# A change to a kernel

A Trainium2 kernel in Tile. Each change is traced through the code before it is run; then its result is given, and at the end why.

## The inputs

From the reference program:

~~~python
D_MODEL = 1024
BATCH = 1
SEQ = 256
DEPTH = 1
N_MIXERS = 3
N_LAYERS_A = len(range(0, DEPTH, N_MIXERS))
N_LAYERS_B = len(range(1, DEPTH, N_MIXERS))
N_LAYERS_C = len(range(2, DEPTH, N_MIXERS))
DEEPNORM_ALPHA = (2.0 * DEPTH) ** 0.25
DEEPNORM_BETA = (8.0 * DEPTH) ** -0.25
LN_EPS = 1e-5
A_HEADS = 8
A_HEAD_DIM = D_MODEL // A_HEADS
MOBA_BLOCK = 256
MOBA_TOPK = 3
MOBA_Q_CHUNK = 16
REL_BUCKETS = 32
REL_MAX_DIST = 128
B_GROUPS = 8
B_WIDTH = 2 * D_MODEL
B_CHUNK = 128
C_HEADS = 4
C_KEY_DIM = D_MODEL // 2
C_VAL_DIM = D_MODEL
C_DK = C_KEY_DIM // C_HEADS
C_DV = C_VAL_DIM // C_HEADS
C_GATE_RANK = 16
C_GATE_NORMALIZER = 16.0
C_CHUNK = 64
C_IN_WIDTH = 2 * C_KEY_DIM + 2 * C_VAL_DIM + C_GATE_RANK
N_EXPERTS = 32
TOP_K = 4
D_EXPERT = D_MODEL
SWIGLU_LIMIT = 7.0
SWIGLU_ALPHA = 1.702
MOE_ROW_BLOCK = 128
MIX_WIDTH = D_MODEL
HGRN_WIDTH = MIX_WIDTH // 2
HGRN_HEADS = 4
HGRN_HEAD_DIM = HGRN_WIDTH // HGRN_HEADS
CONV_WIDTH = MIX_WIDTH - HGRN_WIDTH
CONV_K = 3
def setup_inputs(seed=0):
    out = dict(first_inputs(seed))
    for name, value in second_inputs(seed + 1).items():
        if name != "x":
            out[name + "_2"] = value
    return out
def setup_inputs(seed=0):
    import zlib
    import numpy as np
    out = dict(_drawn_inputs(seed))
    spreads = {}
    factors = {'moe_b_gate_up': 8.0, 'moe_b_down': 7.851, 'hgrn_norm_g_2': 2.713}
    for name, (base, spread) in spreads.items():
        noise = np.random.default_rng([zlib.crc32(name.encode()), seed]).standard_normal(out[name].shape)
        drawn = base * np.exp(spread * noise) if base else spread * noise
        out[name] = __import__('jax').numpy.asarray(drawn.astype(out[name].dtype))
    for name, factor in factors.items():
        out[name] = (out[name] * factor).astype(out[name].dtype)
    return out
~~~

## The kernel

This version passes the check below. Parts that the changes do not touch are left out, as marked.

~~~python
import math
from contextlib import ExitStack
import numpy as np
import concourse.bass as bass
import concourse.tile as tile
from concourse import mybir
from concourse._compat import with_exitstack
F32 = mybir.dt.float32
F32R = mybir.dt.float32r
I32 = mybir.dt.int32
U32 = mybir.dt.uint32
U8 = mybir.dt.uint8
# ... lines 13 to 16 left out
PSUM = bass.MemoryType.PSUM
DRAM = bass.MemoryType.DRAM
P = 128
D = 1024
T = 256
NT = T // P
KT = D // P
NH = 8
NE = 32
TOPK = 4
FF = 1024
CAP = 64
NB = 2
# ... lines 30 to 69 left out
def block_kernel(ctx: ExitStack, tc: tile.TileContext, a: dict, out: bass.AP, dbg=None):
# ... lines 71 to 76 left out
    const = ctx.enter_context(tc.tile_pool(name="const", bufs=1))
    wa = ctx.enter_context(tc.tile_pool(name="wa", bufs=SLOTS_A))
    pools = {}
    dram = ctx.enter_context(tc.tile_pool(name="dram", bufs=1, space=DRAM))
# ... lines 81 to 88 left out
    def load_rows(t, w, r0, n):
        cols = w.shape[1]
# ... lines 91 to 113 left out
    for e in range(NE + 1):
        gu = [(("gu", e, c), load_rows, (w_gu[e], c * 256, 2)) for c in range(4) if e < NE]
        dn = [(("dn", e - 1, c), load_rows, (w_dn[e - 1], c * 512, 4)) for c in range(2) if e > 0]
        loads += dn + gu if e == OVF_AT else gu + dn
# ... lines 118 to 128 left out
    tiles = {}
# ... lines 130 to 150 left out
    hpool = mid.enter_context(tc.tile_pool(name="hpool", bufs=1))
    h1 = hpool.tile([P, NT, D], F32, name="h1")
    G = hpool.tile([P, NT, NE], F32, name="G")
    sel = hpool.tile([P, NT, NE], F32, name="sel")
    R = hpool.tile([P, NT, NE], F32, name="R")
# ... lines 156 to 158 left out
    oh4 = [hpool.tile([P, TOPK, NE], F32, name=f"oh4{tt}") for tt in range(NT)]
# ... lines 160 to 163 left out
    for tt in range(NT):
# ... lines 165 to 173 left out
    wr = const.tile([P, KT, NE], F32, name="wr")
    br = const.tile([1, NE], F32, name="br")
    bgu = const.tile([96, 2 * FF], BF16, name="bgu")
    selb = const.tile([96, NE], BF16, name="selb")
# ... lines 178 to 184 left out
    R_LNG, R_LNB, R_PMIX, R_PFFN, R_NMIX, R_NFFN = (0, 1), (2, 3), 4, 5, 6, 7
# ... lines 186 to 211 left out
    with ExitStack() as c1:
        p1 = c1.enter_context(tc.tile_pool(name="p1", bufs=1))
        ps = c1.enter_context(tc.tile_pool(name="ps1", bufs=1, space=PSUM))
# ... lines 215 to 268 left out
        for tt in range(NT):
            for g in range(2):
                pt = ps.tile([P, 4, P], F32, name="xtp", tag="v", bufs=2)
                for j in range(4):
                    kt = 4 * g + j
                    nc.tensor.transpose(pt[:, j, :], xtok[:, tt, kt * P:(kt + 1) * P], ident)
                dh = xTh[:, 4 * g:4 * g + 4, tt * P:(tt + 1) * P]
                nc.scalar.copy(dh, pt)
                V.tensor_sub(xTl[:, 4 * g:4 * g + 4, tt * P:(tt + 1) * P], pt, f32(dh))
        def turn_bias():
            for g in range(NH // 2):
                pb = ps.tile([P, 512], F32, name="pbr", tag="qk", bufs=2)
                hs = slice(2 * g, 2 * g + 2)
                mm(pb, rev, brev[:, hs, :].rearrange("p h c -> p (h c)"), start=True, stop=True)
                V.tensor_copy(bias[:, hs, :].rearrange("p h c -> p (h c)"), pb)
# ... lines 284 to 290 left out
        def split(pool, piece, shape, tag=None):
            if tag:
                both = pool.tile([P, 2] + shape, F32R, name="hilo", tag=tag)
                hi, lo = both[:, 0], both[:, 1]
            else:
                hi = pool.tile([P] + shape, F32R, name="hi", tag="hi", bufs=3)
                lo = pool.tile([P] + shape, F32R, name="lo", tag="lo", bufs=3)
# ... lines 298 to 314 left out
        def attend(h, qT, kT):
            hl = h % 4
            S = ps.tile([P, 512], F32, name="S", tag="s")
            mm(S[:, 0:256], qT[:, hl, P:T], kT[:, hl, :], start=True, stop=True)
            mm(S[:, 256:384], qT[:, hl, 0:P], kT[:, hl, 0:P], start=True, stop=True)
# ... lines 320 to 333 left out
            pt = ps.tile([P, 512], F32, name="pT", tag="pt")
            nc.tensor.transpose(pt[:, 0:P], L[:, 256:384], ident)
            nc.tensor.transpose(pt[:, P:2 * P], L[:, 0:P], ident)
            nc.tensor.transpose(pt[:, 2 * P:3 * P], L[:, P:2 * P], ident)
            nc.scalar.copy(pT, pt[:, 0:384])
            o = ps.tile([P, 512], F32, name="oT", tag="o")
            sl = slice(hl * P, (hl + 1) * P)
# ... lines 341 to 344 left out
        for g in range(2):
            qkT = []
            for s in range(2):
                w = weight(("qkv", s, g), 2 if g == s == 0 else 5)
                w = w.rearrange("p (k c) -> p k c", c=512)
                for m in range(4):
                    pq = ps.tile([P, T], F32, name="pq", tag="qk", bufs=2)
                    proj_ch(p1, w, m, xTh, xTl, pq)
                    if m == 0:
                        qkT.append(p1.tile([P, 4, T], F32, name="qkT", tag="qkT", bufs=2))
                    nc.scalar.copy(qkT[s][:, m, :], pq)
# ... lines 356 to 359 left out
            pv = [ps.tile([P, 512], F32, name=f"pv{i}", tag="v", bufs=2) for i in range(NT)]
            proj_tok(p1, w, xTh, xTl, pv)
            for tt in range(NT):
                V.tensor_copy(vt[:, tt, :], pv[tt])
# ... lines 364 to 366 left out
        in_order.enter_context(tc.manual_schedule(engines={ET.SP}))
        lnr = []
        for k in range(4):
            pr = ps.tile([P, 512], F32, name="lnr", tag=("m", "s", "pt", "o")[k])
            bcast_row(pr, (R_LNG, R_LNB)[k // 2][0], k % 2)
            lnr.append(pr)
        wo = [weight(("ao", g), 0).rearrange("p (k c) -> p k c", c=D) for g in range(2)]
        pump(first_moe + 4)
        acc = [[ps.tile([P, 512], F32, name=f"ao{tt}{j}", tag=("v", "qk")[tt], bufs=2)
# ... lines 376 to 378 left out
        def out_proj(kt, hi, lo, tt, h, first, last):
            sl = slice(tt * P, (tt + 1) * P)
            mm3(acc[tt][h], oTh[:, kt, sl], oTl[:, kt, sl], hi[:, halves(h)], lo[:, halves(h)],
                first, last)
        def stats(tt):
            st = p1.tile([P, 2, 6], F32, name="lnst", tag="lnst", bufs=2)
            mv = p1.tile([P, 4], F32, name="lnmv", tag="lnmv", bufs=2)
            for h in range(2):
                u = h1[:, tt, halves(h)]
                V.scalar_tensor_tensor(u, xtok[:, tt, halves(h)], ALPHA, acc[tt][h],
# ... lines 389 to 412 left out
        def turn(tt, hT, g):
            pt = ps.tile([P, 4, P], F32, name="htp", tag="v", bufs=2)
            for j in range(4):
                kt = 4 * g + j
                nc.tensor.transpose(pt[:, j, :], h1[:, tt, kt * P:(kt + 1) * P], ident)
            nc.scalar.copy(hT[:, 4 * g:4 * g + 4, :], pt)
        def logits(hT):
            lg = ps.tile([P, NE], F32, name="lg", tag="qk", bufs=2)
# ... lines 421 to 424 left out
        def choose(tt, lg):
            lgs = p1.tile([P, NE], F32, name="lgs", tag="lgs", bufs=2)
# ... lines 427 to 434 left out
            V.tensor_tensor(oh4[tt], iota[:, None, 0:NE].to_broadcast([P, TOPK, NE]),
                            tf[:, 0:TOPK, None].to_broadcast([P, TOPK, NE]), op=OP.is_equal)
# ... lines 437 to 443 left out
        rest = {}
        for kt in range(SHARED, KT):
            rest[kt] = split(p1, wo[kt // 4][:, kt % 4, :], [D], {3: "xTh", 4: "xTl"}.get(kt))
        for h in range(2):
            for kt in range(SHARED, KT):
                out_proj(kt, *rest[kt], 0, h, False, kt == KT - 1)
        for h in range(2):
            for kt in reversed(range(SHARED, KT)):
                out_proj(kt, *rest[kt], 1, h, False, kt == SHARED)
        in_order.enter_context(tc.manual_schedule(engines={ET.PE, ET.DVE, ET.Activation}))
        s0, s1 = stats(0), stats(1)
        next(s0), next(s0), next(s0)
        n0 = scaled(0, next(s0))
        next(n0), next(n0), next(s1), next(s1), next(s1)
        hT = [p1.tile([P, KT, P], F32, name="hT", tag="qkT", bufs=2) for _ in range(NT)]
        turn(0, hT[0], 0)
        turn(0, hT[0], 1)
        n1 = scaled(1, next(s1))
        lg0 = logits(hT[0])
        next(n1)
        turn(1, hT[1], 0)
        next(n1)
        turn(1, hT[1], 1)
        lg1 = logits(hT[1])
        choose(0, lg0)
        pp = ps.tile([P, NT, NE], F32, name="pp", tag="m")
        mm(pp[:, 0, :], tri, sel[:, 0, :], start=True, stop=True)
        V.scalar_tensor_tensor(R[:, 0, :], pp[:, 0, :], 1.0, sel[:, 0, :], op0=OP.add, op1=OP.mult)
        choose(1, lg1)
        mm(pp[:, 1, :], ones, sel[:, 0, :], start=True, stop=False)
        mm(pp[:, 1, :], tri, sel[:, 1, :], start=False, stop=True)
# ... lines 475 to 494 stand in the diff
            V.tensor_scalar(cnt, cnt, float(CAP), float(NE), op0=OP.is_gt, op1=OP.mult)
            V.tensor_copy(cnti, cnt)
            for tt in range(NT):
                nm = p2.tile([P, 2], F32, name="nm", tag="nm", bufs=2)
                V.tensor_scalar(nm[:, 0:1], top[tt][:, 0:1], -1.0, None, op0=OP.mult)
                g4 = p2.tile([P, TOPK], F32, name="g4", tag="g4", bufs=2)
                act(g4, top[tt][:, 0:TOPK], AF.Exp, bias=nm[:, 0:1], scale=1.0,
                    accum_out=nm[:, 1:2])
                V.reciprocal(nm[:, 1:2], nm[:, 1:2])
                V.tensor_scalar(g4, g4, nm[:, 1:2], None, op0=OP.mult)
                V.tensor_tensor(oh4[tt], oh4[tt], g4[:, :, None].to_broadcast([P, TOPK, NE]),
                                op=OP.mult)
                V.tensor_reduce(G[:, tt, :], oh4[tt].rearrange("p k e -> p e k"), axis=AX.X,
                                op=OP.add)
        def forget_bounds():
            V.tensor_sub(lb, prm[:, 0, 20:24], prm[:, 0, 20:24])
            act(lb, lb, AF.Exp)
            sm = p2.tile([P, 4], F32, name="sm", tag="g4", bufs=2)
            V.reciprocal(sm, lb)
            V.tensor_mul(sm, sm, lb)
            V.tensor_sub(lb, sm, sm)
# ... lines 516 to 529 stand in the diff
        batches = {}
        AHEAD = SLOTS_A + len(IN_B) - 1
        def make_batch(b):
            oh = p2.tile([P, NT, NB, CAP], F32, name="oh", tag="oh", bufs=2)
            es = slice(b * NB, (b + 1) * NB)
            for tt in range(NT):
                V.tensor_tensor(oh[:, tt], iota[:, None, 1:CAP + 1].to_broadcast([P, NB, CAP]),
# ... lines 537 to 543 stand in the diff
                        mm(pg[:, j, :], h1[:, tt, kt * P:(kt + 1) * P],
                           oh[:, tt].rearrange("p e s -> p (e s)"),
                           start=(tt == 0), stop=(tt == NT - 1))
                (nc.scalar.copy if kk else V.tensor_copy)(xs[:, 4 * kk:4 * kk + 4, :], pg)
            batches[b] = [xs, oh]
        def weigh_batch(b):
            xs, oh = batches[b]
            wt = p2.tile([P, NT, NB, CAP], F32, name="wt", tag="wt")
            es = slice(b * NB, (b + 1) * NB)
# ... lines 553 to 559 stand in the diff
            wT = p2.tile([P, T], F32, name="wT", tag="wT", bufs=2)
            V.tensor_copy(wT, pw)
            batches[b] = [xs, wT]
        def swiglu(dst, pg, pu):
            gt = p2.tile([P, 512], F32, name="sw_g", tag="sw_g")
            V.tensor_scalar(gt, pg, LIMIT, None, op0=OP.min)
            act(dst, gt, AF.Sigmoid, scale=SW_ALPHA)
            V.tensor_mul(gt, gt, dst)
            V.tensor_scalar(dst, pu, LIMIT, -LIMIT, op0=OP.min, op1=OP.max)
            V.scalar_tensor_tensor(dst, dst, 1.0, gt, op0=OP.add, op1=OP.mult)
# ... lines 570 to 577 stand in the diff
                    c0 = q * FF + h * 512
                    mm(dst[h * CAP:(h + 1) * CAP, :], sel_e, bgu[:, c0:c0 + 512],
                       start=True, stop=False)
            for c in range(4):
                w = weight(("gu", e, c), AHEAD).rearrange("p (k c) -> p k c", c=2 * FF)
                for k in range(2):
                    kt = 2 * c + k
                    for q, dst in ((0, pg), (1, pu)):
                        for h in range(2):
                            c0 = q * FF + h * 512
                            mm(dst[h * CAP:(h + 1) * CAP, :], xs[:, kt, col:col + CAP],
                               w[:, k, c0:c0 + 512], start=False, stop=(kt == KT - 1))
            at = p2.tile([P, 512], F32, name="at", tag="act")
# ... lines 591 to 597 stand in the diff
            nc.any.tensor_copy(aT, pt)
# ... lines 599 to 605 stand in the diff
                    lhs = aT[:, k, c * CAP:(c + 1) * CAP]
                    for h in range(2):
                        mm(pd[h * CAP:(h + 1) * CAP, :], lhs, w[:, k, h * 512:(h + 1) * 512],
                           start=(c == 0 and k == 0), stop=(c == 1 and k == 3))
            if e % 2 == 0:
                ys_pair[e // 2] = p2.tile([P, 2, 512], F32, name="ys", tag="ys")
            ys = ys_pair[e // 2]
            o = (e % 2) * CAP
            for h in range(2):
                (nc.scalar.copy if h else V.tensor_copy)(
                    ys[o:o + CAP, h, :], pd[h * CAP:(h + 1) * CAP, :])
        def combine(lhs, ys, last=False):
# ... lines 618 to 624 stand in the diff
                        V.bn_stats(st2[:, tt, h, :], y[:, tt, cs])
        def overflow():
            n = nc.values_load(cnti[0:1, 0:1], min_val=0, max_val=NE)
            with tc.If(n > 0), tc.For_i(0, n, 1) as e:
                for g in range(2):
                    s0 = CAP + g * P
                    oh = p2.tile([P, NT, P], F32, name="ooh", tag="oh", bufs=2)
                    wt = p2.tile([P, NT, P], F32, name="owt", tag="wt")
                    for tt in range(NT):
                        V.tensor_scalar(oh[:, tt], iota, R[:, tt, bass.ds(e, 1)], float(-s0 - 1),
                                        op0=OP.subtract, op1=OP.is_equal)
                        V.tensor_scalar(wt[:, tt], oh[:, tt], G[:, tt, bass.ds(e, 1)], None,
# ... lines 637 to 655 stand in the diff
                    sel_e = col.to_broadcast([96, P])
                    for q in range(2):
                        for h in range(2):
                            c0 = q * FF + h * 512
                            mm(acc[q][h], sel_e, bgu[:, c0:c0 + 512], start=True, stop=False)
                    for kt in range(KT):
                        for q in range(2):
                            w = p2.tile([P, FF], F32, name="ow", tag="ys")
                            nc.sync.dma_start(
                                w, w_gu[bass.ds(e, 1), kt * P:(kt + 1) * P, q * FF:(q + 1) * FF]
                                .rearrange("o p c -> p (o c)"))
                            for h in range(2):
                                mm(acc[q][h], xs[:, kt, :], w[:, h * 512:(h + 1) * 512],
                                   start=False, stop=(kt == KT - 1))
                    aT = []
                    for h in range(2):
# ... lines 672 to 678 stand in the diff
                        nc.sync.dma_start(w, w_dn[bass.ds(e, 1), kt * P:(kt + 1) * P, :]
                                          .rearrange("o p c -> p (o c)"))
                        for h in range(2):
                            mm(pd[h], aT[kt // 4][:, kt % 4, :], w[:, h * 512:(h + 1) * 512],
                               start=(kt == 0), stop=(kt == KT - 1))
                    ys = xs_tile("oys", [2, 512])
                    for h in range(2):
                        V.tensor_copy(ys[:, h, :], pd[h])
                    combine(wT, ys)
        prev = None
        def finish(e, aT):
            down(e, aT)
            if e % 2 == 1:
                combine(batches.pop(e // NB)[1], ys_pair.pop(e // 2), e == NE - 1)
        make_batch(0)
        in_order.close()
        gates()
        forget_bounds()
        weigh_batch(0)
        for e in range(NE):
            if e == OVF_AT:
                finish(*prev)
                prev = None
                pump(order[("gu", e, 0)] + AHEAD + 1)
                overflow()
                tc.no_sync_barrier()
                make_batch(e // NB)
                weigh_batch(e // NB)
            at = gate_up(e)
            if e == 0:
                start_y()
            if e % NB == NB - 1 and e + 1 < NE and e + 1 != OVF_AT:
                make_batch(e // NB + 1)
                weigh_batch(e // NB + 1)
            if prev is not None:
                finish(*prev)
            prev = (e, transpose_act(at))
        finish(*prev)
    if "y" in dbg:
        nc.sync.dma_start(dbg["y"].rearrange("(n p) d -> p n d", p=P), y)
    mid.close()
    with ExitStack() as c3:
        p3 = c3.enter_context(tc.tile_pool(name="p3", bufs=1, reuse_waits="tile"))
        def pcol(i):
            return prm[:, 0, i:i + 1]
        def fconv(j, tile_):
            if j == 0:
                return prm[:, 0, 40 + tile_:41 + tile_]
            c = (j - 1) * 44 + tile_
            return prm[:, 1, c:c + 1]
        x1 = y
        def split(piece, shape, on_pool=False):
            hi = p3.tile([P] + shape, F32R, name="hi", tag="hi", bufs=3)
            lo = p3.tile([P] + shape, F32R, name="lo", tag="lo", bufs=3)
            nc.scalar.copy(hi, piece)
            (nc.gpsimd if on_pool else V).tensor_sub(lo, piece, f32(hi))
            return hi, lo
        def rms_scale(src_list):
            ss = p3.tile([P, 4], F32, name="ss", tag="ss", bufs=2)
            for i, s in enumerate(src_list):
                junk = p3.tile([P, s.shape[-1]], F32, name="junk", tag="tmpA", bufs=2)
                act(junk, s, AF.Square, accum_out=ss[:, i:i + 1])
            if len(src_list) == 2:
                V.tensor_add(ss[:, 0:1], ss[:, 0:1], ss[:, 1:2])
# ... lines 743 to 749 stand in the diff
                junk = p3.tile([P, 512], F32, name="junk", tag="tmpA", bufs=2)
                act(junk, u[h], AF.Square, accum_out=ss[:, h:h + 1])
                if h == 0:
                    yield
            V.tensor_add(ss[:, 0:1], ss[:, 0:1], ss[:, 1:2])
            act(ss[:, 2:3], ss[:, 0:1], AF.Sqrt, bias=eps_rms, scale=1.0 / D)
            yield
            V.reciprocal(ss[:, 3:4], ss[:, 2:3])
            pts = []
            for h in range(2):
# ... lines 760 to 766 stand in the diff
                yield
            for h in range(2):
                dst = (slice(None), slice(4 * h, 4 * h + 4), slice(tt * P, (tt + 1) * P))
# ... lines 770 to 784 stand in the diff
        def add_normed(psums, tt, pg, dst_fn):
            rs = rms_scale(psums)
            for h in range(2):
                cs = slice(h * 512, (h + 1) * 512)
                tm = p3.tile([P, 512], F32, name="anm", tag="tmpB", bufs=2)
                nc.scalar.mul(tm, psums[h], rs)
# ... lines 791 to 809 stand in the diff
                    parts.append(split(wv[:, 2 * kk:2 * kk + 2, :], [2, 512], True))
                    return
                hi = pm.tile([P, 2, 512], F32R, name="hi3", tag="cx")
                lo = pm.tile([P, 2, 512], F32R, name="lo3", tag="cy")
                nc.scalar.copy(hi, wv[:, 2 * kk:2 * kk + 2, :])
                nc.gpsimd.tensor_sub(lo, wv[:, 2 * kk:2 * kk + 2, :], f32(hi))
                parts.append((hi, lo))
            def proj_v(tt):
                sl = slice(tt * P, (tt + 1) * P)
                for kt in range(KT):
                    hi, lo = parts[kt // 2]
                    mm3(pv[tt], hh[:, kt, sl], hl[:, kt, sl], hi[:, kt % 2, :], lo[:, kt % 2, :],
                        kt == 0, kt == KT - 1)
            def norm2(tt):
                mv = p3.tile([P, 4], F32, name="mv2", tag="mv", bufs=2)
                V.bn_aggr(mv[:, 0:2], st2[:, tt].rearrange("p a b -> p (a b)"))
                act(mv[:, 2:3], mv[:, 1:2], AF.Sqrt, bias=eps_ln, scale=1.0)
                yield
                V.reciprocal(mv[:, 2:3], mv[:, 2:3])
                V.scalar_tensor_tensor(mv[:, 3:4], mv[:, 0:1], -1.0, mv[:, 2:3],
                                       op0=OP.mult, op1=OP.mult)
                u = [x1[:, tt, h * 512:(h + 1) * 512] for h in range(2)]
                act(u[1], u[1], AF.Identity, bias=mv[:, 3:4], scale=mv[:, 2:3])
                V.tensor_scalar(u[0], u[0], mv[:, 0:1], mv[:, 2:3],
                                op0=OP.subtract, op1=OP.mult)
                yield
                for h in range(2):
                    V.tensor_mul(u[h], u[h], lnr[h])
                    V.tensor_add(u[h], u[h], lnr[2 + h])
                    yield
            in_order = tc.manual_schedule(engines={ET.PE, ET.DVE, ET.Activation})
            with in_order:
# ... lines 842 to 848 stand in the diff
                next(m1)
                proj_v(0)
                next(m1), next(m1), next(m1)
                proj_v(1)
            for tt in range(NT):
                nc.any.tensor_copy(vt[:, tt, :], pv[tt])
            if "h2" in dbg:
                nc.sync.dma_start(dbg["h2"].rearrange("(n p) d -> p n d", p=P), x1)
            QP = pm.tile([P, 4, T], F32, name="QP")
            KS = pm.tile([P, 4, T], F32, name="KS")
            TA = pm.tile([P, 4 * T], F32, name="TA")
            TB = pm.tile([P, 2 * T], F32, name="TB")
            PD = pm.tile([P, 3, 4, P], F32, name="PD")
            gs = pm.tile([P, 4, T], F32, name="gs")
            cx = pm.tile([P, 4, T], F32, name="cx")
            cy = pm.tile([P, 4, T], F32, name="cy")
            def sig(src, scale=1.0):
                s = p3.tile([P, T], F32, name="sg", tag="sg", bufs=3)
                act(s, src, AF.Sigmoid, scale=scale)
                return s
            def evac(c, m, pq):
                if c == 1:
                    s = sig(pq)
                    V.tensor_scalar(TA[:, m * T:(m + 1) * T], s, oml[:, m:m + 1], lb[:, m:m + 1],
                                    op0=OP.mult, op1=OP.add)
                    s = sig(pq, -1.0)
                    V.tensor_scalar(KS[:, m, :], s, oml[:, m:m + 1], None, op0=OP.mult)
                elif c == 0:
                    s = sig(pq)
                    V.scalar_tensor_tensor(QP[:, m, :], pq, P ** -0.5, s, op0=OP.mult, op1=OP.mult)
                elif c == 3:
                    s = sig(pq)
                    V.scalar_tensor_tensor(gs[:, m, :], pq, pcol(16 + m), s, op0=OP.mult, op1=OP.mult)
                elif c == 5:
                    nc.scalar.copy(cx[:, m, :], pq)
                elif c == 6:
                    V.tensor_mul(cx[:, m, :], cx[:, m, :], pq)
                    act(cy[:, m, :], cx[:, m, :], AF.Identity, bias=0.0, scale=pcol(24 + 8 + m))
                    V.scalar_tensor_tensor(cy[:, m, 1:T], cx[:, m, 0:T - 1], pcol(24 + 4 + m),
                                           cy[:, m, 1:T], op0=OP.mult, op1=OP.add)
                    V.scalar_tensor_tensor(cy[:, m, 2:T], cx[:, m, 0:T - 2], pcol(24 + m),
                                           cy[:, m, 2:T], op0=OP.mult, op1=OP.add)
                elif c == 4:
                    V.tensor_mul(cy[:, m, :], cy[:, m, :], pq)
            wtile = {}
            def unit(c, m):
                if m == 0:
# ... lines 896 to 902 stand in the diff
                evac(c, m, pq)
            for c in (1, 0):
                for m in range(4):
                    unit(c, m)
            rest = [(c, m) for c in (3, 5, 6, 4) for m in range(4)]
            def some_units(n):
                for _ in range(n):
                    if rest:
# ... lines 911 to 923 stand in the diff
                    if lv < 0:
                        V.tensor_tensor(PD[:, 2 * tt], px,
                                        ident[:, None, :].to_broadcast([P, 4, P]), op=OP.mult)
                    else:
                        V.copy_predicated(PD[:, 2 * tt],
                                          masks[:, lv, None, :].to_broadcast([P, 4, P]), px)
            scores(-1)
            V.tensor_mul(QP.rearrange("p h t -> p (h t)"), QP.rearrange("p h t -> p (h t)"), TA)
            tot, other = TA, TB
            for lv in range(8):
                scores(lv)
                some_units(1)
                if lv == 7:
                    break
                H = 1 << lv
                nb = 4 * T // (2 * H)
                tv = tot[:, 0:2 * nb].rearrange("p (b two) -> p b two", two=2)
                qv = QP.rearrange("p h t -> p (h t)").rearrange("p (b two s) -> p b two s", two=2, s=H)
                kv = KS.rearrange("p h t -> p (h t)").rearrange("p (b two s) -> p b two s", two=2, s=H)
                V.tensor_tensor(qv[:, :, 1, :], qv[:, :, 1, :],
                                tv[:, :, 0:1].to_broadcast([P, nb, H]), op=OP.mult)
                V.tensor_tensor(kv[:, :, 0, :], kv[:, :, 0, :],
                                tv[:, :, 1:2].to_broadcast([P, nb, H]), op=OP.mult)
                V.tensor_tensor(other[:, 0:nb], tv[:, :, 0], tv[:, :, 1], op=OP.mult)
# ... lines 948 to 954 stand in the diff
                    mm(po[:, j, :], vt[:, 0, sl], PD[:, 0:2, h, :], start=True, stop=False)
                    mm(po[:, j, P:T], vt[:, 1, sl], PD[:, 2, h, :], start=False, stop=True)
# ... lines 957 to 970 stand in the diff
                src = mx[:, kt, :] if kt < 4 else cy[:, kt - 4, :]
                nc.scalar.copy(mh[:, kt, :], src)
                V.tensor_sub(ml[:, kt, :], src, f32(mh[:, kt, :]))
            if "mix" in dbg:
# ... lines 975 to 981 stand in the diff
                    sl = slice(tt * P, (tt + 1) * P)
                    for h in range(2):
                        cs = slice(h * 512, (h + 1) * 512)
                        mm3(acc[h], mh[:, kt, sl], ml[:, kt, sl], hi[:, cs], lo[:, cs],
                            kt == 0, kt == KT - 1)
# ... lines 987 to 1004 stand in the diff
                    for kt in range(KT):
                        mm3(pu[:, g, :], hi[:, kt, :], lo[:, kt, :], hh[:, kt, :], hl[:, kt, :],
                            kt == 0, kt == KT - 1)
                cv = []
                for g in range(2):
                    ch = g * NFB + j
                    c = pf.tile([P, T], F32, name=f"cv{g}", tag=f"cv{g}", bufs=2)
                    act(c, pu[:, g, :], AF.Identity, bias=0.0, scale=fconv(2, ch))
                    V.scalar_tensor_tensor(c[:, 1:T], pu[:, g, 0:T - 1], fconv(1, ch), c[:, 1:T],
                                           op0=OP.mult, op1=OP.add)
                    V.scalar_tensor_tensor(c[:, 2:T], pu[:, g, 0:T - 2], fconv(0, ch), c[:, 2:T],
                                           op0=OP.mult, op1=OP.add)
                    cv.append(c)
                s = p3.tile([P, T], F32, name="fsg", tag="sg", bufs=3)
                act(s, cv[0], AF.Sigmoid)
                V.tensor_mul(s, s, cv[0])
                V.tensor_mul(s, s, cv[1])
                ah = pf.tile([P, T], F32R, name="ah", tag="ah", bufs=3)
                al = pf.tile([P, T], F32R, name="al", tag="al", bufs=3)
                nc.scalar.copy(ah, s)
                V.tensor_sub(al, s, f32(ah))
                return ah, al
            def fdown(j, ah, al):
                if j % 4 == 0:
                    wd[0] = weight(("fd", j // 4)).rearrange("p (k c) -> p k c", c=D)
                hi, lo = split(wd[0][:, j % 4, :], [D])
                for tt in range(NT):
                    sl = slice(tt * P, (tt + 1) * P)
                    for h in range(2):
                        cs = slice(h * 512, (h + 1) * 512)
                        mm3(acc[tt][h], ah[:, sl], al[:, sl], hi[:, cs], lo[:, cs],
                            j == 0, j == NFB - 1)
            prev = None
            for j in range(NFB):
                cur = (j, *up(j))
                if prev is not None:
# ... lines 1041 to 1047 stand in the diff
                nc.sync.dma_start(out[0, tt * P:(tt + 1) * P, :], ot)
_INS = ["x", "rel_bias", "a_w_in", "a_w_out", "ln_g", "ln_b", "moe_w_router", "moe_b_router",
        "moe_w_gate_up", "moe_b_gate_up", "moe_w_down", "moe_b_down", "lb_param_2", "w_in_2",
        "w_out_2", "conv_w_2", "ffn_w_up_2", "ffn_conv_w_2", "ffn_w_down_2", "hgrn_norm_g_2",
        "pre_mix_g_2", "post_mix_g_2", "pre_ffn_g_2", "post_ffn_g_2"]
def kernel(**inputs):
    import concourse.bacc as _bacc
    from concourse.bass_utils import run_bass_kernel_spmd as _run
    nc = _bacc.Bacc("TRN2", target_bir_lowering=False, num_devices=1)
    arrays, args = {}, {}
    given = {n: np.ascontiguousarray(inputs[n]) for n in _INS}
    given.update(shape_constants())
    for name, arr in given.items():
        arrays[f"in_{name}_dram"] = arr
        args[name] = nc.dram_tensor(f"in_{name}_dram", arr.shape, mybir.dt.from_np(arr.dtype),
                                    kind="ExternalInput").ap()
    out = nc.dram_tensor("out_0_dram", (1, T, D), F32, kind="ExternalOutput").ap()
    with tile.TileContext(nc) as tc:
        block_kernel(tc, args, out)
    r = _run(nc, [arrays], core_ids=[0])
    return r.results[0]["out_0_dram"]
~~~

## The check

Each version is built for the chip and then run in the instruction-level simulator with its race detector on. The run must end, and the outputs must be finite and agree with the reference within bounds. A version can fail by a data race, a semaphore race, a deadlock, NaN or inf, wrong values, a read of memory that it has not written, or a refusal by the build. The simulator fills memory that was never written with NaN and refuses most reads of bytes that still belong to an earlier tile. Tile gives a tile its slot at its first write; tiles of one tag take their slots in the order in which the code first writes them, while other ready work may be reordered; a deadlock over slots is found when the kernel is built.

## Change 1, to the kernel above

~~~diff
--- before.py
+++ after.py
@@ -475,20 +475,20 @@
         V.scalar_tensor_tensor(R[:, 1, :], pp[:, 1, :], 1.0, sel[:, 1, :], op0=OP.add, op1=OP.mult)
     if "h1" in dbg:
         nc.sync.dma_start(dbg["h1"].rearrange("(n p) d -> p n d", p=P), h1)
+    psum = ctx.enter_context(tc.tile_pool(name="ps2", bufs=2, space=PSUM, reuse_waits="tile"))
+    def bank(name, shape, tag):
+        return psum.tile(shape, F32, name=name, tag=tag)
     y = xtok
     with ExitStack() as c2:
         pools["b"] = c2.enter_context(tc.tile_pool(name="wb", bufs=1, reuse_waits="tile"))
         pump(first_moe + SLOTS_A + len(IN_B))
         p2 = c2.enter_context(tc.tile_pool(name="p2", bufs=1, reuse_waits="tile"))
-        psw = c2.enter_context(tc.tile_pool(name="psw", bufs=1, space=PSUM, reuse_waits="tile"))
-        pst = c2.enter_context(tc.tile_pool(name="pst", bufs=1, space=PSUM, reuse_waits="tile"))
-        ps = c2.enter_context(tc.tile_pool(name="ps2", bufs=1, space=PSUM, reuse_waits="tile"))
         def xs_tile(n, shape):
             return p2.tile([P] + shape, F32, name=n, tag="xs")
         bdn = p2.tile([NE, D], F32, name="bdn", tag="ys")
         nc.gpsimd.dma_start(bdn, a["moe_b_down"][0])
         def gates():
-            pc = pst.tile([P, NE], F32, name="pcnt", tag="t")
+            pc = bank("pcnt", [P, NE], "t")
             mm(pc, ones, sel[:, 0, :], start=True, stop=False)
             mm(pc, ones, sel[:, 1, :], start=False, stop=True)
             V.tensor_reduce(cnt, pc, axis=AX.X, op=OP.max)
@@ -516,14 +516,14 @@
             V.tensor_scalar(oml, lb, -1.0, 1.0, op0=OP.mult, op1=OP.add)
         def start_y():
             GT = p2.tile([NE, T], F32, name="GT", tag="wt")
-            gp = pst.tile([P, 512], F32, name="gp", tag="t")
+            gp = bank("gp", [P, 512], "t")
             for tt in range(NT):
                 nc.tensor.transpose(gp[0:NE, tt * P:(tt + 1) * P], G[:, tt, :], ident)
             V.tensor_copy(GT, gp[0:NE, 0:T])
             for tt in range(NT):
                 for h in range(2):
                     cs = slice(h * 512, (h + 1) * 512)
-                    pb = ps.tile([P, 512], F32, name="pb", tag="m", bufs=2)
+                    pb = bank("pb", [P, 512], "m")
                     mm(pb, GT[:, tt * P:(tt + 1) * P], bdn[:, cs], start=True, stop=True)
                     V.scalar_tensor_tensor(y[:, tt, cs], h1[:, tt, cs], ALPHA, pb,
                                            op0=OP.mult, op1=OP.add)
@@ -537,7 +537,7 @@
                                 R[:, tt, es, None].to_broadcast([P, NB, CAP]), op=OP.is_equal)
             xs = xs_tile("xs", [KT, NB * CAP])
             for kk in range(KT // 4):
-                pg = ps.tile([P, 4, NB * CAP], F32, name="pgat", tag="m", bufs=2)
+                pg = bank("pgat", [P, 4, NB * CAP], "m")
                 for j in range(4):
                     kt = 4 * kk + j
                     for tt in range(NT):
@@ -553,7 +553,7 @@
             for tt in range(NT):
                 V.tensor_tensor(wt[:, tt], oh[:, tt],
                                 G[:, tt, es, None].to_broadcast([P, NB, CAP]), op=OP.mult)
-            pw = pst.tile([P, T], F32, name="pw", tag="t")
+            pw = bank("pw", [P, T], "t")
             for tt in range(NT):
                 nc.tensor.transpose(pw[:, tt * P:(tt + 1) * P],
                                     wt[:, tt].rearrange("p e s -> p (e s)"), ident)
@@ -570,8 +570,8 @@
         def gate_up(e):
             xs, _ = batches[e // NB]
             col = (e % NB) * CAP
-            pg = psw.tile([P, 512], F32, name="pg", tag="g", bufs=2)
-            pu = psw.tile([P, 512], F32, name="pu", tag="u", bufs=2)
+            pg = bank("pg", [P, 512], "g")
+            pu = bank("pu", [P, 512], "u")
             sel_e = selb[:, e:e + 1].to_broadcast([96, CAP])
             for q, dst in ((0, pg), (1, pu)):
                 for h in range(2):
@@ -591,7 +591,7 @@
             swiglu(at, pg, pu)
             return at
         def transpose_act(at, tag="aT"):
-            pt = pst.tile([P, 4, P], F32, name="atp", tag="t")
+            pt = bank("atp", [P, 4, P], "t")
             for j in range(4):
                 nc.tensor.transpose(pt[:, j, :], at[:, j * P:(j + 1) * P], ident)
             aT = p2.tile([P, 4, P], F32, name="aT", tag=tag)
@@ -599,7 +599,7 @@
             return aT
         ys_pair = {}
         def down(e, aT):
-            pd = pst.tile([P, 512], F32, name="pd", tag="d")
+            pd = bank("pd", [P, 512], "t")
             for c in range(2):
                 w = weight(("dn", e, c), AHEAD).rearrange("p (k c) -> p k c", c=D)
                 for k in range(4):
@@ -618,7 +618,7 @@
             for tt in range(NT):
                 for h in range(2):
                     cs = slice(h * 512, (h + 1) * 512)
-                    pc = ps.tile([P, 512], F32, name="pc", tag="m", bufs=2)
+                    pc = bank("pc", [P, 512], "m")
                     mm(pc, lhs[:, tt * P:(tt + 1) * P], ys[:, h, :], start=True, stop=True)
                     V.tensor_add(y[:, tt, cs], y[:, tt, cs], pc)
                     if last:
@@ -637,19 +637,19 @@
                                         op0=OP.mult)
                     xs = xs_tile("oxs", [KT, P])
                     for kk in range(KT // 4):
-                        pg = ps.tile([P, 4, P], F32, name="opgat", tag="m", bufs=2)
+                        pg = bank("opgat", [P, 4, P], "m")
                         for j in range(4):
                             kt = 4 * kk + j
                             for tt in range(NT):
                                 mm(pg[:, j, :], h1[:, tt, kt * P:(kt + 1) * P], oh[:, tt],
                                    start=(tt == 0), stop=(tt == NT - 1))
                         V.tensor_copy(xs[:, 4 * kk:4 * kk + 4, :], pg)
-                    pw = pst.tile([P, T], F32, name="opw", tag="t")
+                    pw = bank("opw", [P, T], "t")
                     for tt in range(NT):
                         nc.tensor.transpose(pw[:, tt * P:(tt + 1) * P], wt[:, tt], ident)
                     wT = p2.tile([P, T], F32, name="owT", tag="wT", bufs=2)
                     V.tensor_copy(wT, pw)
-                    acc = [[psw.tile([P, 512], F32, name=f"oa{q}{h}", tag="gu"[q], bufs=2)
+                    acc = [[bank(f"oa{q}{h}", [P, 512], "gu"[q])
                             for h in range(2)] for q in range(2)]
                     col = p2.tile([96, 1], BF16, name="ocol", tag="lgs", bufs=2)
                     V.tensor_copy(col, selb[:, bass.ds(e, 1)])
@@ -672,7 +672,7 @@
                         at = p2.tile([P, 512], F32, name="oat", tag="act")
                         swiglu(at, acc[0][h], acc[1][h])
                         aT.append(transpose_act(at, ("aT", "sw_g")[h]))
-                    pd = [(pst, ps)[h].tile([P, 512], F32, name=f"opd{h}", tag="dm"[h], bufs=1 + h)
+                    pd = [bank(f"opd{h}", [P, 512], "tm"[h])
                           for h in range(2)]
                     for kt in range(KT):
                         w = p2.tile([P, D], F32, name="owd", tag="ys")
@@ -743,7 +743,7 @@
             act(ss[:, 2:3], ss[:, 0:1], AF.Sqrt, bias=eps_rms, scale=1.0 / D)
             V.reciprocal(ss[:, 3:4], ss[:, 2:3])
             return ss[:, 3:4]
-        def pre_norm(tt, ps, tag, grow, hh, hl):
+        def pre_norm(tt, grow, hh, hl):
             ss = p3.tile([P, 4], F32, name="pss", tag="pss", bufs=2)
             u = [x1[:, tt, h * 512:(h + 1) * 512] for h in range(2)]
             for h in range(2):
@@ -760,7 +760,7 @@
                 xn = p3.tile([P, 512], F32, name="xn", tag="tmpB", bufs=2)
                 V.scalar_tensor_tensor(xn, u[h], ss[:, 3:4], grow[:, h, :],
                                        op0=OP.mult, op1=OP.mult)
-                pt = ps.tile([P, 4, P], F32, name="ntp", tag=tag, bufs=2)
+                pt = bank("ntp", [P, 4, P], "t")
                 for j in range(4):
                     nc.tensor.transpose(pt[:, j, :], xn[:, j * P:(j + 1) * P], ident)
                 pts.append(pt)
@@ -770,15 +770,15 @@
                 nc.scalar.copy(hh[dst], pts[h])
                 V.tensor_sub(hl[dst], pts[h], f32(hh[dst]))
             yield
-        def row_in_sbuf(row, ps, ptag, pool, tag):
+        def row_in_sbuf(row, ptag, pool, tag):
             r = pool.tile([P, 2, 512], F32, name="row", tag=tag)
             for h in range(2):
-                pr = ps.tile([P, 512], F32, name="rowp", tag=ptag, bufs=2)
+                pr = bank("rowp", [P, 512], ptag)
                 bcast_row(pr, row, h)
                 nc.scalar.copy(r[:, h, :], pr)
             return r
-        def row_on_all(row, ps, tag):
-            pg = [ps.tile([P, 512], F32, name=f"pgn{h}", tag=tag, bufs=2) for h in range(2)]
+        def row_on_all(row, tag):
+            pg = [bank(f"pgn{h}", [P, 512], tag) for h in range(2)]
             for h in range(2):
                 bcast_row(pg[h], row, h)
             return pg
@@ -791,19 +791,18 @@
                 V.tensor_mul(tm, tm, pg[h])
                 V.tensor_add(dst_fn(h), x1[:, tt, cs], tm)
         with ExitStack() as c4:
-            ps = c4.enter_context(tc.tile_pool(name="ps3", bufs=1, space=PSUM, reuse_waits="tile"))
             pm = c4.enter_context(tc.tile_pool(name="pm", bufs=1, reuse_waits="tile"))
             lnr = []
             for k in range(4):
-                pr = ps.tile([P, 512], F32, name="lnr2", tag=("pq", "v")[k // 2], bufs=2)
+                pr = bank("lnr2", [P, 512], ("g", "u")[k // 2])
                 bcast_row(pr, (R_LNG, R_LNB)[k // 2][1], k % 2)
                 lnr.append(pr)
-            grow = row_in_sbuf(R_NMIX, ps, "tp", pm, "gs")
+            grow = row_in_sbuf(R_NMIX, "g", pm, "gs")
             hh = p3.tile([P, KT, T], F32R, name="hh", tag="hh")
             hl = p3.tile([P, KT, T], F32R, name="hl", tag="hl")
             vt = pm.tile([P, NT, HW], F32, name="vt2")
             wv = weight(("w2", 2)).rearrange("p (k c) -> p k c", c=512)
-            pv = [ps.tile([P, 512], F32, name=f"pv{i}", tag="x", bufs=2) for i in range(NT)]
+            pv = [bank(f"pv{i}", [P, 512], "m") for i in range(NT)]
             parts = []
             def split_v(kk):
                 if kk < 3:
@@ -842,7 +841,7 @@
                 for kk in range(3):
                     split_v(kk)
                 n0, n1 = norm2(0), norm2(1)
-                m0, m1 = (pre_norm(tt, ps, "tp", grow, hh, hl) for tt in range(NT))
+                m0, m1 = (pre_norm(tt, grow, hh, hl) for tt in range(NT))
                 next(n0), next(n0), next(n0), next(m0), next(n0), next(n1), next(m0), next(n1)
                 next(m0), next(m0), next(n1), next(m0), next(m1), next(n1)
                 split_v(3)
@@ -896,7 +895,7 @@
                     wtile[c] = weight(("w2", c)).rearrange("p (k c) -> p k c", c=512)
                 w = wtile[c]
                 hi, lo = split(w[:, :, m * P:(m + 1) * P], [KT, P], m % 2 == 1)
-                pq = ps.tile([P, T], F32, name="pq2", tag="pq", bufs=2)
+                pq = bank("pq2", [P, T], "g")
                 for kt in range(KT):
                     mm3(pq, hi[:, kt, :], lo[:, kt, :], hh[:, kt, :], hl[:, kt, :],
                         kt == 0, kt == KT - 1)
@@ -911,13 +910,13 @@
                         unit(*rest.pop(0))
             def scores(lv):
                 if lv == 7:
-                    px = ps.tile([P, 4, P], F32, name="px", tag="x", bufs=2)
+                    px = bank("px", [P, 4, P], "m")
                     for h in range(4):
                         mm(px[:, h, :], KS[:, h, 0:P], QP[:, h, P:T], start=True, stop=True)
                     V.tensor_copy(PD[:, 1], px)
                     return
                 for tt in range(NT):
-                    px = ps.tile([P, 4, P], F32, name="px", tag="x", bufs=2)
+                    px = bank("px", [P, 4, P], "m")
                     sl = slice(tt * P, (tt + 1) * P)
                     for h in range(4):
                         mm(px[:, h, :], KS[:, h, sl], QP[:, h, sl], start=True, stop=True)
@@ -948,7 +947,7 @@
                 tot, other = other, tot
             mx = KS
             for hp in range(2):
-                po = ps.tile([P, 2, T], F32, name="po", tag="x", bufs=2)
+                po = bank("po", [P, 2, T], "m")
                 for j in range(2):
                     h = 2 * hp + j
                     sl = slice(h * P, (h + 1) * P)
@@ -957,14 +956,14 @@
                 some_units(1)
                 sq = p3.tile([P, 2, T], F32, name="sq", tag="tmpB", bufs=2)
                 act(sq, po, AF.Square)
-                pn = ps.tile([P, 2, T], F32, name="pn", tag="tp", bufs=2)
+                pn = bank("pn", [P, 2, T], "t")
                 mm(pn, ones, sq, start=True, stop=True)
                 act(sq, pn, AF.Sqrt, bias=eps_rms, scale=1.0 / P)
                 V.reciprocal(sq, sq)
                 V.tensor_mul(sq, sq, po)
                 V.tensor_mul(mx[:, 2 * hp:2 * hp + 2, :], sq, gs[:, 2 * hp:2 * hp + 2, :])
             some_units(len(rest))
-            pg = row_on_all(R_PMIX, ps, "x")
+            pg = row_on_all(R_PMIX, "m")
             mh = p3.tile([P, KT, T], F32R, name="mh", tag="hh")
             ml = p3.tile([P, KT, T], F32R, name="ml", tag="hl")
             for kt in range(KT):
@@ -975,7 +974,7 @@
                 nc.sync.dma_start(dbg["mix"].rearrange("(k p) t -> p k t", p=P), f32(mh))
             wo = [weight(("o2", g)).rearrange("p (k c) -> p k c", c=D) for g in range(2)]
             for tt in range(NT):
-                acc = [ps.tile([P, 512], F32, name=f"mo{tt}{j}", tag=("pq", "v")[tt], bufs=2)
+                acc = [bank(f"mo{tt}{j}", [P, 512], ("g", "u")[tt])
                        for j in range(2)]
                 for kt in range(KT):
                     hi, lo = split(wo[kt // 4][:, kt % 4, :], [D], kt % 3 == 2)
@@ -987,18 +986,17 @@
                 add_normed(acc, tt, pg, lambda h: x1[:, tt, h * 512:(h + 1) * 512])
             hh = p3.tile([P, KT, T], F32R, name="hh2", tag="hh")
             hl = p3.tile([P, KT, T], F32R, name="hl2", tag="hl")
-            grow = row_in_sbuf(R_NFFN, ps, "tp", pm, "cx")
-            for step in zip(*[pre_norm(tt, ps, "tp", grow, hh, hl) for tt in range(NT)]):
+            grow = row_in_sbuf(R_NFFN, "t", pm, "cx")
+            for step in zip(*[pre_norm(tt, grow, hh, hl) for tt in range(NT)]):
                 pass
         with ExitStack() as c5:
-            ps = c5.enter_context(tc.tile_pool(name="ps4", bufs=1, space=PSUM, reuse_waits="tile"))
             pf = c5.enter_context(tc.tile_pool(name="pf", bufs=1, reuse_waits="tile"))
-            acc = [[ps.tile([P, 512], F32, name=f"fa{i}{j}") for j in range(2)] for i in range(NT)]
+            acc = [[bank(f"fa{i}{j}", [P, 512], "gu"[i]) for j in range(2)] for i in range(NT)]
             wu, wd = {}, {}
             def up(j):
                 if j % 2 == 0:
                     wu[0] = weight(("up", j // 2)).rearrange("p (g k c) -> p g k c", g=2, c=256)
-                pu = ps.tile([P, 2, T], F32, name="pu4", tag="u", bufs=2)
+                pu = bank("pu4", [P, 2, T], "m")
                 for g in range(2):
                     o = (j % 2) * P
                     hi, lo = split(wu[0][:, g, :, o:o + P], [KT, P])
@@ -1041,7 +1039,7 @@
                     fdown(*prev)
                 prev = cur
             fdown(*prev)
-            pg = row_on_all(R_PFFN, ps, "g")
+            pg = row_on_all(R_PFFN, "t")
             for tt in range(NT):
                 ot = pf.tile([P, D], F32, name="ot", tag="ot", bufs=2)
                 add_normed(acc[tt], tt, pg, lambda h: ot[:, h * 512:(h + 1) * 512])
~~~

### Trace

1. The diff, hunk by hunk.
 - Hunk 1: pools `psw`, `pst` and the phase-2 `ps` go. One PSUM pool `ps2`, `bufs=2`, is entered on `ctx`, with helper `bank(name, shape, tag)`. `pcnt` takes tag t.
 - Hunk 2: `gp` to t, `pb` to m.
 - Hunks 3, 4: `pgat` to m, `pw` to t.
 - Hunk 5: `pg`, `pu` to g, u.
 - Hunks 6, 7: `atp` to t; `pd` moves from its own tag d to t.
 - Hunk 8: `pc` to m.
 - Hunks 9, 10: overflow tiles: `opgat` m, `opw` t, `oa` g/u, `opd` t and m.
 - Hunks 11 to 13: `pre_norm`, `row_in_sbuf`, `row_on_all` lose the pool argument; `ntp` takes t, and the row helpers take a tag from the caller.
 - Hunk 14: `ps3` goes; `lnr2` takes g, g, u, u; `row_in_sbuf(R_NMIX, "g", ...)`; `pv` takes m.
 - Hunk 15: the `pre_norm` call.
 - Hunks 16 to 19: `pq2` g, `px` m, `po` m, `pn` t, `row_on_all(R_PMIX, "m")`.
 - Hunks 20 to 23: `mo` g/u, the R_NFFN row t, `fa` g/u, `pu4` m, `row_on_all(R_PFFN, "t")`.

2. PSUM space. Tags are t, m, g, u, each with `bufs=2`: 8 slots. The largest tile is `[P, 4, P]` or `[P, 2, T]` in F32, 2048 bytes per partition, one bank. The PSUM page of the Trainium skill gives 8 banks of 2 KiB, so the pool takes exactly all of them. Pool `ps1` belongs to `c1`, whose block ends before `if "h1" in dbg`. Pools `ps3` and `ps4` are both removed, so nothing else asks for banks. The space closes.

3. Pool lifetime. `ps2` is entered on `ctx` after `hpool` was entered on `mid`, and `mid.close()` comes first. The former is PSUM, the latter SBUF. No printed line ties the two spaces' release order together; this remains a small unknown.

4. Phase 2, tag t. `pcnt` is written by two matmuls and reduced into `cnt`, then is free. `pw` is copied to `wT`, and `gp` to `GT`. For expert 0: `atp` is copied to `aT`. For expert 1, `finish(0, aT)` runs `down` with `pd`, copied to `ys` by two copies, then `atp` of expert 1. Could `pd` wait on a tile whose release needs `pd`? At any time, the earlier t tiles are `atp` (released by its copy) and `pw` (released by its copy); neither copy reads `pd`. At e = 15 and at e = 31 the sequence is the same. It closes by `nc.any.tensor_copy(aT, pt)` and the `ys` copies.

5. Overflow body. `acc` holds g, g, u, u: `oa00`, `oa01`, `oa10`, `oa11`, two per tag. While these live, only t is asked for, by `transpose_act`. Then `opd0` takes t and `opd1` takes m; the `opgat` tiles were copied to `xs`. `combine` asks for m after `V.tensor_copy(ys[:, h, :], pd[h])`. One of the two m slots is free in any case. No cycle here. Loop entry follows `finish(*prev)`, so no PSUM tile is open across it.

6. Phase 3 start. Trace tag g. `lnr` for k = 0 and 1: `("g", "u")[k // 2]` is g both times. `lnr[0]` and `lnr[1]` therefore hold both g slots; `lnr[2]`, `lnr[3]` hold both u slots. The next request is `grow = row_in_sbuf(R_NMIX, "g", pm, "gs")`, whose loop makes `rowp` for h = 0 and h = 1 with tag g. This third g tile must have `lnr[0]` released before `bcast_row(pr, row, h)` can write it. Question: what reads `lnr[0]` last, and can that read be reached without `grow`?

7. Readers of `lnr[0]`. In `norm2`, `V.tensor_mul(u[h], u[h], lnr[h])` with h = 0, once for `n0` and once for `n1`. Yields of `norm2`: step 1 after the Sqrt, step 2 after the scale and shift, step 3 after h = 0, step 4 after h = 1. So the release of `lnr[0]` follows step 3 of `n1`.

8. Readers of `grow`. In `pre_norm`: step 1 is Square of h = 0; step 2 is the second Square, the add and the Sqrt; step 3 is the reciprocal and `xn` for h = 0 with `grow[:, h, :]`, plus transposes; step 4 is the same for h = 1; step 5 evacuates. The yield after `pts.append(pt)` stands at the loop body's indentation, so it is taken per h.

9. Order in the block. It is under `tc.manual_schedule(engines={ET.PE, ET.DVE, ET.Activation})`, which fixes the DVE order to the written order. The first line of calls: n0 1, n0 2, n0 3, m0 1, n0 4, n1 1, m0 2, n1 2. The second: m0 3, m0 4, n1 3, m0 5, m1 1, n1 4. On DVE, `xn` of m0 step 3 therefore stands before the `lnr[0]` multiply of n1 step 3.

10. The chain. m0 step 3 reads `grow[:, 0, :]`. That is written by `nc.scalar.copy(r[:, h, :], pr)`. That copy reads `rowp` 0, written by a matmul into a g slot. The g slot comes free only after n1 step 3 on DVE. n1 step 3 is behind m0 step 3 in the fixed DVE order. The cycle is closed.

11. Can it be escaped? `rowp` could take the other g slot, but that is `lnr[1]`, last read at n1 step 4, later still. The `row_in_sbuf` call is outside the manual block, so PE or ACT might defer it; deferring does not help, since its matmul must still come before m0 step 3. The old code gave `rowp` tag tp while `lnr2` had pq and v, so the chain is new. No input value enters it.

12. Remaining phase 3, tag m: `pv` is copied to `vt`, then `px`, `po`, then two `pgn` tiles held through both `add_normed` calls. Nothing else asks for m until `pu4`. Tag t: `ntp` two for m0, evacuated at m0 step 5 before m1 step 3; then `pn`, the R_NFFN `rowp` pair, and `ntp` again outside manual order, where evacuations may move ahead. Tag g: `pq2` units end at `some_units(len(rest))` before `mo0`. These close.

13. Phase 4: `fa` holds g, g, u, u to the end; `pu4` uses m; `pgn` uses t. Four tags, no overlap of demand. It closes.

14. Weighing. The cycle of step 10 depends on slot counts, the reads through `grow`, the order in which the code first writes the g tiles and the written DVE order, so it holds on every schedule and is found at the build, before any simulated value. The pool-release order of step 3 is a minor unknown and would not remove it. The forecast is a deadlock over the g slots at the R_NMIX row.

Verdict before the run: it deadlocks (chance of passing: 3 in 100).

### Result

The version deadlocked.

~~~text
DeadlockException: Deadlock detected!
Tile rowp_5146 (needed by I-5147, InstMatmult from kernel.py::189) is waiting for a slot of tag 'g' of pool 'ps2' (bufs=2); all of that tag's slots are held by lnr2_5133, lnr2_5136.
Tile hi_5310 (needed by I-5312, InstTensorCopy from kernel.py::733) is waiting for a slot of tag 'hi' (without tag= or offset=, a tile's tag is its name) of pool 'p3' (bufs=3); all of that tag's slots are held by hi_5161, hi_5165, hi_5169.
Tile w_5065 (needed by I-5066, InstDMACopy from kernel.py::86) is waiting for a slot of tag 'w' (without tag= or offset=, a tile's tag is its name) of pool 'wa' (bufs=6); all of that tag's slots are held by w_4970, w_5007, w_5017, w_5027, w_5037, w_5055.
If the tiles on a line above must be live at the same time, raise bufs= for their tag or give some of them another tag.
  line 1063, in kernel: with tile.TileContext(nc) as tc:
~~~

## Trying a fix

Step 10 found it: rowp_5146 is the R_NMIX row tile, and lnr2_5133 and lnr2_5136, filling tag 'g' of ps2 (bufs=2), are `lnr[0]` and `lnr[1]`. The 'hi' and 'w' lines queue behind it. The row needs a tag whose slots free before `norm2` ends.

~~~diff
--- before.py
+++ after.py
@@ -798,5 +798,5 @@
                 bcast_row(pr, (R_LNG, R_LNB)[k // 2][1], k % 2)
                 lnr.append(pr)
-            grow = row_in_sbuf(R_NMIX, "g", pm, "gs")
+            grow = row_in_sbuf(R_NMIX, "t", pm, "gs")
             hh = p3.tile([P, KT, T], F32R, name="hh", tag="hh")
             hl = p3.tile([P, KT, T], F32R, name="hl", tag="hl")
~~~

Both `rowp` tiles now take t, whose earlier holders are released by phase 2 copies that need no `grow`. Their own scalar copies free the slots for the `ntp` pair of m0, which step 5 of m0 evacuates before step 3 of m1. The pool stays at eight banks, and this is the old tp arrangement. The remaining risk is a second fault, perhaps from tiles that now share slots across phases; the other tags trace clean. Chance of passing: 90 in 100.

The patched version passed the check.

The pass confirms that tag `t` for the `R_NMIX` row removes the cycle. It says nothing of other orders or inputs, and the patched version was not run on a chip. For the check this cures the fault. The try's condition, slots that free "before `norm2` ends", is too loose: `lnr[0]` is itself released at `n1` step 3, before `norm2(1)` ends. The slots must come free without waiting for `m0` step 3. The patch gives up one tag choice of the change: the row now takes turns with the expert tiles before it and with `ntp` after it. The `R_NFFN` row already takes `t`, and the code shows no other place to mend.

## Why change 1 failed

The deciding rule comes from the stated check: a tile gets its slot at its first write, and waits while other tiles hold all slots of its tag. A tile may therefore not wait for slots whose last readers the manual order puts behind work that needs that tile. Before the change, `rowp` used tag `tp` while `lnr2` used `pq` and `v`, so neither waited on the other.

On a chip. The build stops while the instructions are being ordered, so no program exists and nothing reaches a chip.

The trace in hindsight. The forecast was right, and by the cause the message names. Steps 6 to 10 decided it, and the step counts of `norm2` and `pre_norm` recount correctly against the two `next` lines. Step 1 is false in "Hunks 20 to 23": the diff has 22 hunks, and the one with the `R_NFFN` row also holds `fa` and `pu4`. Step 3's doubt about pool release order is settled by the patched version, which still enters `ps2` on `ctx` and passed. Steps 5, 12 and 13 found no other slot cycle, and that pass agrees. Step 4 is false where it says that the earlier `t` tiles are `atp` and `pw` "at any time": just before expert 1's `pd` come expert 0's `pd` and expert 1's `atp`. The earlier `pd` is released by its copies to `ys`, so no cycle follows. Step 4 is also false where it calls the sequence at e = 31 the same as at e = 1: `e + 1 < NE` fails there, so no next batch is made and no `pw` is asked for. That removes a request and adds no cycle.

To carry over. When PSUM tags are merged into one pool, list for each tag the tiles still live at every new request, and check whether all of their last readers stand, by data or by a manual schedule, behind something that needs the requested tile.
